# A change to a kernel

A Trainium2 kernel in Tile. Each change is traced through the code before it is run; then its result is given, and at the end why.

## The inputs

From the reference program:

~~~python
D_MODEL = 1024
BATCH = 1
SEQ = 512
DEPTH = 2
DEC_BATCH = 8
DEC_SEQ = 16
PAST_LEN = 512
CHUNK = 64
D_MIX = D_MODEL
D_LRU = D_MIX // 4
LRU_HEADS = 4
LRU_BLOCK = D_LRU // LRU_HEADS
CONV_W = 4
LRU_C = 8.0
D_SSM = D_MIX // 4
SSM_GROUP = 16
SSM_GROUPS = D_SSM // SSM_GROUP
SSM_STATE = 64
HEAD_DIM = 64
N_Q_HEADS = (D_MIX // 2) // HEAD_DIM
N_KV_HEADS = 2
GQA_GROUP = N_Q_HEADS // N_KV_HEADS
D_ATT = N_Q_HEADS * HEAD_DIM
D_KV = N_KV_HEADS * HEAD_DIM
WINDOW = 128
BAND_PREV = WINDOW // CHUNK
ROPE_THETA = 10000.0
D_IN = 2 * D_LRU + D_SSM + D_ATT + 2 * D_KV
D_FF = 4 * D_MODEL
RMS_EPS = 1e-6
NEG_INF = -1e30
kernel_name = "hybrid_rglru_s5_swa_stream_step"
F32 = jnp.float32
~~~

The reference program's inputs, by name, type and shape:

~~~text
x_prompt: float32 [1, 512, 1024]
x_sample: float32 [8, 16, 1024]
cache_conv_a: float32 [2, 8, 3, 256]
state_lru: float32 [2, 8, 256]
state_ssm_re: float32 [2, 8, 16, 64]
state_ssm_im: float32 [2, 8, 16, 64]
cache_k: float32 [2, 8, 128, 2, 64]
cache_v: float32 [2, 8, 128, 2, 64]
norm1: float32 [2, 1024]
w_in: float32 [2, 1024, 1536]
conv_w: float32 [2, 4, 256]
conv_b: float32 [2, 256]
w_rg: float32 [2, 4, 64, 64]
b_rg: float32 [2, 256]
w_ig: float32 [2, 4, 64, 64]
b_ig: float32 [2, 256]
lru_lambda: float32 [2, 256]
ssm_a_re: float32 [2, 16, 64]
ssm_a_im: float32 [2, 16, 64]
ssm_b_re: float32 [2, 16, 64, 16]
ssm_b_im: float32 [2, 16, 64, 16]
ssm_c_re: float32 [2, 16, 16, 64]
ssm_c_im: float32 [2, 16, 16, 64]
ssm_d: float32 [2, 256]
ssm_log_dt: float32 [2, 16]
w_glu: float32 [2, 256, 256]
b_glu: float32 [2, 256]
attn_sinks: float32 [2, 8]
w_out: float32 [2, 1024, 1024]
norm2: float32 [2, 1024]
w_up: float32 [2, 1024, 4096]
w_down: float32 [2, 4096, 1024]
norm_f: float32 [1024]
~~~

## The kernel

This version passes the check below. Parts that the changes do not touch are left out, as marked.

~~~python
import math
from contextlib import ExitStack
import numpy as np
import concourse.bass as bass
import concourse.tile as tile
from concourse import mybir
from concourse._compat import with_exitstack
from concourse.masks import make_identity
F32 = mybir.dt.float32
F32R = mybir.dt.float32r
I32 = mybir.dt.int32
AF = mybir.ActivationFunctionType
OP = mybir.AluOpType
AX = mybir.AxisListType
DM = 1024
NG = 320
DEPTH = 2
PAST = 512
_INS = [
    "x_prompt", "x_sample", "cache_conv_a", "state_lru", "state_ssm_re", "state_ssm_im", "cache_k", "cache_v",
    "norm1", "w_in", "conv_w", "conv_b", "w_rg", "b_rg", "w_ig", "b_ig", "lru_lambda",
    "ssm_a_re", "ssm_a_im", "ssm_b_re", "ssm_b_im", "ssm_c_re", "ssm_c_im", "ssm_d", "ssm_log_dt",
    "w_glu", "b_glu", "attn_sinks", "w_out", "norm2", "w_up", "w_down", "norm_f",
]
_OUTS = [
# ... lines 26 to 28 left out
def _rope_tables():
# ... lines 30 to 32 left out
    for g in range(2):
        pos[g, :256] = 256 * g + np.arange(256)
        pos[g, 256:] = PAST + np.tile(np.arange(16), 4)
# ... lines 36 to 41 left out
def _cols(a):
    a = np.asarray(a)
    return a.reshape(-1, 128).T
_SM = ["norm1", "norm2", "conv_w", "conv_b", "b_rg", "b_ig", "lru_lambda", "ssm_d", "b_glu", "norm_f"]
def _layout(inputs):
    I = {n: np.asarray(inputs[n]) for n in _INS}
    A = {}
# ... lines 49 to 51 left out
    def tiles(w):
        return w.reshape(8, 128, -1, 128).transpose(2, 1, 0, 3)
# ... lines 54 to 57 left out
    A["w_in"] = np.stack([tiles(I["w_in"][l][:, ccol]) for l in range(DEPTH)])
# ... lines 59 to 93 left out
    coll = R["coll"].transpose(0, 3, 2, 1).reshape(2, 36, 256)
# ... lines 95 to 104 left out
class Carve:
    def __init__(self, t):
        self.t = t
    def at(self, off, *shape, parts=128):
        n = 1
        for s in shape:
            n *= s
        v = self.t[0:parts, off:off + n]
        if len(shape) == 2:
            v = v.rearrange("p (a b) -> p a b", b=shape[1])
        elif len(shape) == 3:
            v = v.rearrange("p (a b c) -> p a b c", b=shape[1], c=shape[2])
        elif len(shape) == 4:
            v = v.rearrange("p (a b c d) -> p a b c d", b=shape[1], c=shape[2], d=shape[3])
        return v
@with_exitstack
def encoder_kernel(ctx: ExitStack, tc: tile.TileContext, a, o):
    nc = tc.nc
    PE, V, S, G = nc.tensor, nc.vector, nc.scalar, nc.gpsimd
    mm = PE.matmul
    tt = V.tensor_tensor
    act = S.activation
    def gcopy(out, in_):
        return G.tensor_scalar(out, in_, 1.0, 0.0, OP.mult, OP.add)
    def pool(name, bufs, **kw):
        return ctx.enter_context(tc.tile_pool(name=name, bufs=bufs, **kw))
# ... lines 131 to 133 left out
    tp = pool("tp", 1)
    pm = pool("pm", 1, space=bass.MemoryType.PSUM)
    banks = {"mm": 3, "sm": 4, "fin": 1}
    def bank(tag):
        return pm.tile([128, 512], F32, tag=tag, name=tag, bufs=banks[tag])
    def bank3(tag, b, c):
        return bank(tag)[:, 0:b * c].rearrange("p (b c) -> p b c", c=c)
    def transpose(out, in_):
        n = in_.shape[0]
        PE.transpose(out, in_, ident[0:n, 0:n])
    def bigr():
        return big.tile([128, 8, 2, NG], F32R, tag="big", name="bigr")
    def bigf():
        return big.tile([128, 5192], F32, tag="big", name="bigf")
    ident = cst.tile([128, 128], F32, name="ident")
    make_identity(nc, ident)
    ones = cst.tile([128, 1], F32, name="ones")
    G.memset(ones, 1.0 / DM)
    act(cst.tile([128, 1], F32, name="early"), ones, AF.Exp)
    sgn = cst.tile([128, 1], F32, name="sgn")
    G.memset(sgn[0:64], -1.0)
    G.memset(sgn[64:128], 1.0)
    msg = cst.tile([128, 1], F32, name="msg")
    G.memset(msg[0:64], 1.0)
    G.memset(msg[64:128], -1.0)
    xT = cst.tile([128, 2, 8, NG], F32, name="xT")
    sm = cst.tile([128, a["sm"].shape[1]], F32, name="sm")
# ... lines 161 to 171 left out
    nskp = cst.tile([128, 2, 4], F32, name="nskp")
    nsks = cst.tile([128, 2], F32, name="nsks")
    hcols = cst.tile([128, 12], F32, name="hcols")
    l2sp = cst.tile([128, 2, 4], F32, name="l2sp")
    Mm = cst.tile([128, 8, 4, 16], F32, name="Mm")
    G.memset(Mm, 0.0)
    tab = cst.tile([128, 3840], F32, name="tab")
    setup = [bigf(), 0]
    def stile(parts, *shape):
        n = 1
        for v in shape:
            n *= v
        v = Carve(setup[0]).at(setup[1], *shape, parts=parts)
        setup[1] += n
        return v
    def dma(out, in_):
        return nc.sync.dma_start(out, in_)
    def wload(src, n):
        raw = wp.tile([128, 4, 128], F32, tag="raw", name="raw", bufs=4)
        dma(raw, src[:, 4 * n:4 * n + 4])
        return raw
    def wunit(src, raws=None):
        out = []
        for n in range(2):
            raw = raws[n] if raws else wload(src, n)
            h = wp.tile([128, 4, 128], F32R, tag="wh", name="wh")
            l = wp.tile([128, 4, 128], F32R, tag="wl", name="wl", bufs=4)
            act(h, raw, AF.Copy)
            tt(l, raw, h.bitcast(F32), OP.subtract)
            out.append((h, l))
        return out
    def wfull(src, raws=None):
        if raws:
            return raws
        l = wp.tile([128, 4, 128], F32R, tag="wl", name="wl", bufs=4).bitcast(F32)
        h = wload(src, 0)
        dma(l, src[:, 4:8])
        return h, l
    class Unit:
        def __init__(self, src, prods, norm=None, full=False, raws=None):
            self.src, self.prods, self.norm, self.full, self.raws = src, prods, norm, full, raws
            self.w = self.mid = None
        def load(self):
            if self.w is None:
                self.w = wfull(self.src, self.raws) if self.full else wunit(self.src, self.raws)
        def half(self, pt, m, n):
            for k in range(4 * n, 4 * n + 4):
                if self.full:
                    mm(pt, lhsT=self.w[n][:, k % 4], rhs=m[:, k], start=k == 0, stop=k == 7)
                else:
                    h, l = self.w[n]
                    mm(pt, lhsT=h[:, k % 4], rhs=m[:, k, 0], start=k == 0, stop=False)
                    mm(pt, lhsT=h[:, k % 4], rhs=m[:, k, 1], start=False, stop=False)
                    mm(pt, lhsT=l[:, k % 4], rhs=m[:, k, 0], start=False, stop=k == 7)
    def stream(items):
        items = list(items)
        units = [i for i in items if isinstance(i, Unit)]
        wait, late = [], []
        def clear(all_=False):
            for f in late:
                f()
            late.clear()
            while wait and (wait[0][0].norm is None or wait[0][0].norm.r is not None):
                unit, evac, pt = wait.pop(0)
                more = evac(pt)
                if more is not None:
                    late.append(more)
        for it in items:
            if not isinstance(it, Unit):
                it()
                continue
            it.load()
            n = units.index(it) + 1
            if n < len(units):
                units[n].load()
            for m, evac in it.prods:
                m = m() if callable(m) else m
                pt = bank("mm")[:, 0:NG]
                for half in range(2):
                    it.half(pt, m, half)
                    if half == 0:
                        if it.mid:
                            it.mid()
                            it.mid = None
                        clear()
                    yield
                wait.append((it, evac, pt))
            it.w = None
        clear()
        clear()
        assert not wait
    def run(*gens):
        for g in gens:
            for _ in g:
                pass
    def weave(steps, n, fill, m):
        done = 0
        for i in range(n):
            next(steps, None)
            while done < (i + 1) * m // n:
                next(fill, None)
                done += 1
    class Norm:
        def __init__(self, g, gain, full=False):
            self.g, self.gain, self.full = g, gain, full
            if full:
                self.h = Carve(bigf()).at(0, 8, NG)
            else:
                self.h = bigr() if gain is not None else None
            self.ss = tp.tile([128, NG], F32, tag="ss", name="ss", bufs=1)
            self.todo, self.r = [], None
        def scaled(self, k):
            x = xT[:, self.g, k]
            if self.full:
                V.tensor_scalar(self.h[:, k], x, self.gain(k), None, OP.mult)
            elif self.gain is not None:
                c = self.gain(k)
                act(self.h[:, k, 0], x, AF.Copy, scale=c)
                V.scalar_tensor_tensor(self.h[:, k, 1], x, c, self.h[:, k, 0].bitcast(F32), OP.mult, OP.subtract)
        def square(self, k):
            x = xT[:, self.g, k]
            if k == 0:
                act(self.ss, x, AF.Square)
            else:
                sq = tp.tile([128, NG], F32, tag="sq", name="sq", bufs=1)
                tail = self.gain is None and k > 5
                if tail:
                    tt(sq, x, x, OP.mult)
                else:
                    act(sq, x, AF.Square)
                if k == 7 and tail:
                    self.todo.append((sq, False, True))
                elif k == 7 or tail:
                    V.scalar_tensor_tensor(self.ss, self.ss, 1e-6 * DM / 128, sq, OP.add, OP.add)
                    self.todo.append((self.ss, True, not tail))
                else:
                    G.tensor_tensor(self.ss, self.ss, sq, OP.add)
        def sums(self, v, start, stop):
            if start:
                self.bank = bank("fin")
            for i, t0 in enumerate((0, 128, 192)):
                mm(self.bank[:, 320 + i:321 + i], lhsT=v[:, t0:t0 + 128], rhs=ones, start=start and i == 0, stop=stop and i == 2)
        def flush(self):
            for t in self.todo:
                self.sums(*t)
            self.todo = []
        def add(self, k):
            self.scaled(k)
            self.square(k)
        def rsqrt(self):
            x = self.bank[:, 320:323]
            w = tp.tile([128, 2, 3], F32, tag="rsq", name="rsq", bufs=2)
            wi = tp.tile([128, 3], I32, tag="rsqi", name="rsqi", bufs=2)
# ... lines 325 to 335 left out
        def finish(self):
            with tc.high_priority():
                self.r = self.broadcast(self.rsqrt())
        def broadcast(self, y):
            b = self.bank[:, 0:NG]
            for i, (t0, p0) in enumerate(((0, 0), (128, 0), (256, 64))):
                n = 128 - p0
                mm(b[:, t0:t0 + n], lhsT=y[p0:128, i:i + 1].to_broadcast([n, 128]), rhs=ident[p0:128, p0:128], start=True, stop=True)
            r = tp.tile([128, NG], F32, tag="r", name="r", bufs=2)
            act(r, b, AF.Copy, scale=0.375)
            return r
    def small_prep():
        for n, name in enumerate(("b_rg", "b_ig", "b_glu")):
            V.tensor_scalar(hcols[:, 4 * n:4 * n + 4], cols[:, W[name]:W[name] + 4], 0.5, None, OP.mult)
        V.tensor_scalar(nskp, skp, -1.0, None, OP.mult)
        V.tensor_scalar(nsks, sks, -1.0, None, OP.mult)
# ... lines 352 to 367 left out
    def lru_const():
        lam = cols[:, W["lru_lambda"]:W["lru_lambda"] + 4]
        w = stile(128, 4, 4)
        z, z2, p, mx = (w[:, i] for i in range(4))
        both = stile(128, 2, 36)
        ab, y = both[:, 0, 0:4], both[:, 1, 0:4]
        V.tensor_scalar(mx, lam, -1.0, 0.0, OP.mult, OP.max)
        V.scalar_tensor_tensor(ab, lam, -1.0, lam, OP.mult, OP.min)
        V.tensor_copy(both[:, 0, 4:36], cT[:, 64:96])
        exp_small(both[:, 1], both[:, 0], 36)
        V.tensor_scalar(z, y, 2.0, None, OP.add)
        V.reciprocal(z, z)
        tt(z, z, y, OP.mult)
        tt(z2, z, z, OP.mult)
        V.tensor_scalar(p, z2, 1.0 / 15, 1.0 / 13, OP.mult, OP.add)
        for c in (1.0 / 11, 1.0 / 9, 1.0 / 7, 1.0 / 5, 1.0 / 3, 1.0):
            tt(p, p, z2, OP.mult)
            V.tensor_scalar(p, p, c, None, OP.add)
        tt(p, p, z, OP.mult)
        V.scalar_tensor_tensor(p, p, 2.0, mx, OP.mult, OP.add)
        V.tensor_scalar(l2sp[:, 0], p, -4.0, None, OP.mult)
        V.tensor_scalar(l2sp[:, 1], p, 2.0, None, OP.mult)
        return both[:, 1, 4:36]
    s5s = cst.tile([128, 9, 32], F32, name="s5s")
    AR, AIS, C4, S4, RHO, A4R, A4I, FR, FIS = (s5s[:, i] for i in range(9))
    def s5_small(dt):
        lr, li = cT[:, 0:32], cT[:, 32:64]
        w = stile(128, 13, 32)
        x, mag, th, k, r, ar, c1, sn, ai, den, t1, t2, nr = (w[:, i] for i in range(13))
        tt(x, lr, dt, OP.mult)
        exp_small(mag, x, 32)
        tt(th, li, dt, OP.mult)
        V.tensor_scalar(k, th, 0.15915494309189535, 12582912.0, OP.mult, OP.add)
        V.tensor_scalar(k, k, 12582912.0, None, OP.subtract)
        V.scalar_tensor_tensor(r, k, -6.28125, th, OP.mult, OP.add)
        V.scalar_tensor_tensor(r, k, -1.93500518798828125e-3, r, OP.mult, OP.add)
        V.scalar_tensor_tensor(r, k, -3.0199159819e-7, r, OP.mult, OP.add)
        V.tensor_scalar(r, r, -3.1415925, 3.1415925, OP.max, OP.min)
        act(sn, r, AF.Sin)
        act(ar, r, AF.Abs)
        V.tensor_scalar(ar, ar, -1.0, 1.57079632679, OP.mult, OP.add)
        act(c1, ar, AF.Sin)
        tt(AR, mag, c1, OP.mult)
        tt(ai, mag, sn, OP.mult)
        V.tensor_scalar(AIS, ai, sgn, None, OP.mult)
        tt(den, lr, lr, OP.mult)
        tt(t1, li, li, OP.mult)
        tt(den, den, t1, OP.add)
        V.reciprocal(den, den)
        V.tensor_scalar(nr, AR, -1.0, None, OP.add)
        tt(t1, nr, lr, OP.mult)
        tt(t2, ai, li, OP.mult)
        tt(t1, t1, t2, OP.add)
        tt(FR, t1, den, OP.mult)
        tt(t1, ai, lr, OP.mult)
        tt(t2, nr, li, OP.mult)
        tt(t1, t1, t2, OP.subtract)
        tt(t1, t1, den, OP.mult)
        V.tensor_scalar(FIS, t1, sgn, None, OP.mult)
        for _ in range(2):
            tt(t1, sn, c1, OP.mult)
            tt(t2, sn, sn, OP.mult)
            V.tensor_scalar(c1, t2, -2.0, 1.0, OP.mult, OP.add)
            V.tensor_scalar(sn, t1, 2.0, None, OP.mult)
        V.tensor_copy(C4, c1)
        V.scalar_tensor_tensor(S4, sn, -1.0, sgn.to_broadcast([128, 32]), OP.mult, OP.mult)
        tt(t1, mag, mag, OP.mult)
        tt(RHO, t1, t1, OP.mult)
        tt(A4R, RHO, C4, OP.mult)
        V.scalar_tensor_tensor(A4I, RHO, -1.0, S4, OP.mult, OP.mult)
    def cmul(eng, out, jout, wr, wis, z, jz, tmp, conj=False):
        A, B = (OP.subtract, OP.add) if conj else (OP.add, OP.subtract)
        eng.tensor_tensor(tmp, wis, jz, OP.mult)
        eng.tensor_tensor(out, wr, z, OP.mult)
        eng.tensor_tensor(out, out, tmp, A)
        if jout is not None:
            eng.tensor_tensor(tmp, wis, z, OP.mult)
            eng.tensor_tensor(jout, wr, jz, OP.mult)
            eng.tensor_tensor(jout, jout, tmp, B)
    def s5_const(L, K):
# ... lines 448 to 450 left out
        K["B"] = cst.tile([128, 8, 128], F32, name="Bm")
        K["C"] = cst.tile([128, 16, 4, 16], F32, name="Cm")
# ... lines 453 to 481 left out
        M = K["M"]
# ... lines 483 to 497 left out
        n = 2
        while n < 64:
            h = n // 2
            cm_, sm_ = cos[:, :, n:n + 1], s1[:, :, n:n + 1]
            ch, sh = cos[:, :, h:h + 1], s1[:, :, h:h + 1]
            t1 = tmp[:, :, 0:1]
            e1.tensor_tensor(cm_, ch, ch, OP.mult)
            e1.tensor_tensor(t1, sh, sh, OP.mult)
            e1.tensor_tensor(cm_, cm_, t1, OP.subtract)
            e1.tensor_tensor(sm_, ch, sh, OP.mult)
            e1.tensor_tensor(sm_, sm_, sm_, OP.add)
            m = n - 1
# ... lines 510 to 526 left out
    def layer_small(L, P):
        gg = cst.tile([128, 1024], F32, tag="gg", name="gg")
        dma(gg, a["gg"][L])
        P["bd"] = [gg[:, 256 * n:256 * n + 256].rearrange("p (t c) -> p t c", t=2) for n in range(2)]
        P["wglu"] = gg[:, 512:1024].rearrange("p (k c) -> p k c", k=2)
        P["s0"] = s0v[:, L]
        P["coll"] = cst.tile([128, 2, 36], F32, tag="coll", name="coll")
        P["send"] = cst.tile([128, 144], F32, tag="send", name="send")
        P["S5"] = {}
        yield from s5_const(L, P["S5"])
    def gelu2(eng, out, x):
        w = tp.tile([128, NG], F32, tag="gw", name="gw", bufs=1)
        act(w, x, AF.Square, scale=math.sqrt(0.044715))
        eng.scalar_tensor_tensor(w, w, 1.0, x, OP.add, OP.mult)
        act(w, w, AF.Tanh, scale=0.7978845608028654)
        V.scalar_tensor_tensor(out, w, 1.0, x, OP.add, OP.mult)
    class Proj:
        pass
    def in_alloc(q):
        q.uap = tp.tile([128, 2, 336], F32, tag="uap", name="uap", bufs=1)
        q.ub = tp.tile([128, 2, NG], F32, tag="ub", name="ub", bufs=2)
        q.q = tp.tile([128, 4, 256], F32, tag="q", name="q", bufs=2)
        q.qS = tp.tile([128, 4, 4, 16], F32, tag="qS", name="qS", bufs=2)
        q.ga = tp.tile([128, 2, NG], F32, tag="ga", name="ga", bufs=1)
        q.kS = tp.tile([128, 64], F32, tag="kS", name="kS", bufs=1)
        q.vS = tp.tile([128, 64], F32, tag="vS", name="vS", bufs=1)
    def in_evac(L, P, g, q, kind, i, pt):
        r = q.r
        early = q.early[kind] if kind in q.early else 0
        if kind == "ub" and i < early:
            act(q.ub[:, i], pt, AF.Copy)
            G.tensor_tensor(q.ub[:, i], q.ub[:, i], r, OP.mult)
        elif kind == "ua" and i < early:
            u = q.uap[:, i]
            v = u[:, 259:335].rearrange("p (b t) -> p b t", t=19)[:, :, 3:19]
            act(u[:, 3:259], pt[:, 0:256], AF.Copy)
            act(v, pt[:, 256:320].rearrange("p (b t) -> p b t", t=16), AF.Copy)
            G.tensor_tensor(u[:, 3:259], u[:, 3:259], r[:, 0:256], OP.mult)
            G.tensor_tensor(v, v, r[:, 256:320].rearrange("p (b t) -> p b t", t=16), OP.mult)
        elif kind == "ua":
            u = q.uap[:, i]
            tt(u[:, 3:259], pt[:, 0:256], r[:, 0:256], OP.mult)
            tt(u[:, 259:335].rearrange("p (b t) -> p b t", t=19)[:, :, 3:19],
               pt[:, 256:320].rearrange("p (b t) -> p b t", t=16), r[:, 256:320].rearrange("p (b t) -> p b t", t=16), OP.mult)
        elif kind == "ub":
            tt(q.ub[:, i], pt, r, OP.mult)
        elif kind == "ga":
            t = tp.tile([128, NG], F32, tag="t", name="t", bufs=2)
            tt(t, pt, r, OP.mult)
            gelu2(V, q.ga[:, i], t)
        elif kind == "v":
            vT = tp.tile([128, NG], F32, tag="t", name="t", bufs=2)
            tt(vT, pt, r, OP.mult)
            gcopy(q.vS, vT[:, 256:320])
            def turn():
                b = bank3("sm", 2, 128)
                for j in range(2):
                    transpose(b[:, j], vT[:, 128 * j:128 * j + 128])
                act(kvs[L]["vt"][:, 2 * g:2 * g + 2], b, AF.Copy)
                dma(o["vs"][L, g], q.vS)
                if g == 1:
                    dma(o["vp"][L], kvs[L]["vt"][:, 3])
            return turn
        else:
            sw = tp.tile([128, NG], F32, tag="sw", name="sw", bufs=2)
            for p in range(0, 128, 64):
                act(sw[p:p + 32], pt[p + 32:p + 64], AF.Copy)
                act(sw[p + 32:p + 64], pt[p:p + 32], AF.Copy)
            G.tensor_tensor(sw, sw, q.sinr, OP.mult)
            if kind == "q":
                t = tp.tile([128, NG], F32, tag="t", name="t", bufs=2)
                tt(t, pt, q.cosr, OP.mult)
                tt(q.q[:, i], t[:, 0:256], sw[:, 0:256], OP.add)
                v4 = lambda z: z[:, 256:320].rearrange("p (b t) -> p b t", t=16)
                tt(q.qS[:, :, i], v4(t), v4(sw), OP.add)
            else:
                t = tp.tile([128, NG], F32, tag="t", name="t", bufs=2)
                tt(t, pt, q.cosr, OP.mult)
                tt(kvs[L]["kT"][:, 256 * g:256 * g + 256], t[:, 0:256], sw[:, 0:256], OP.add)
                tt(q.kS, t[:, 256:320], sw[:, 256:320], OP.add)
                dma(o["ks"][L, g], q.kS)
                if g == 1:
                    dma(o["kp"][L], kvs[L]["kT"][:, 384:512])
    kvs = {}
    def in_proj(L, g, norm, q, raws=None):
        w_in = a["w_in"][L]
        units = [("ua", 0), ("ua", 1), ("ub", 0), ("ub", 1), ("k", 0), ("v", 0)]
        units += [("q", i) for i in range(4)] + [("ga", 0), ("ga", 1)]
        def begin():
            if g == 0:
                kvs[L] = {"kT": cst.tile([128, 512], F32, tag="kT", name="kT"), "vt": cst.tile([128, 4, 128], F32, tag="vt", name="vt")}
            in_alloc(q)
            q.early = {"ua": 2, "ub": 2} if L == 0 and g == 0 else {"ua": 2}
        def factors():
            norm.finish()
            q.r = norm.r
            cs = tp.tile([128, 2, NG], F32, tag="cs", name="cs", bufs=1)
            q.cosr, q.sinr = cs[:, 0], cs[:, 1]
            dma(cs, a["rope"][g])
            for t in (q.cosr, q.sinr):
                G.tensor_tensor(t, t, q.r, OP.mult)
        def evac(kind, i):
            def f(pt):
                with tc.high_priority() if norm.full else ExitStack():
                    return in_evac(L, None, g, q, kind, i, pt)
            return f
        items = [Unit(w_in[n], [(lambda: norm.h, evac(kind, i))], norm, norm.full, raws if n == 0 else None)
                 for n, (kind, i) in enumerate(units)]
        items[1].mid, items[2].mid = norm.flush, factors
        return [begin] + items
    def lru(L, P, g, q, mix, c):
        u = q.uap
        LP = 332
        us = u[:, :, 259:335].rearrange("p c (b t) -> p c b t", t=19)
        if g == 0:
            G.memset(u[:, :, 0:3], 0.0)
        else:
            gcopy(u[:, :, 0:3], P["coll"][:, :, 33:36])
        gcopy(us[:, :, :, 0:3], ccT[:, :, 24 * L + 12 * g:24 * L + 12 * g + 12].rearrange("p c (b t) -> p c b t", t=3))
        col = lambda name, n: cols[:, W[name] + n:W[name] + n + 1]
        x2, t2, i2 = (c.at(3200 + 2 * LP * n, 2, LP) for n in range(3))
        for ct in range(2):
            xc, t_, i_ = x2[:, ct], t2[:, ct], i2[:, ct]
            act(xc, u[:, ct, 0:LP], AF.Identity, scale=col("conv_w", 8 * L + ct), bias=col("conv_b", 2 * L + ct))
            for j in range(1, 4):
                V.scalar_tensor_tensor(xc, u[:, ct, j:j + LP], col("conv_w", 8 * L + 2 * j + ct), xc, OP.mult, OP.add)
        for ct in range(2):
            xc, t_, i_ = x2[:, ct], t2[:, ct], i2[:, ct]
            yield
            gcopy(P["coll"][:, ct, 9 + 12 * g:21 + 12 * g].rearrange("p (b t) -> p b t", t=3), us[:, ct, :, 16:19])
            gcopy(P["coll"][:, ct, 33:36], u[:, ct, 256:259])
            for n, dst in enumerate((t_, i_)):
                b = bank("sm")[:, 0:LP]
                mm(b, lhsT=P["bd"][n][:, ct], rhs=xc, start=True, stop=True)
                act(dst, b, AF.Tanh, scale=0.5, bias=hcols[:, 4 * n + 2 * L + ct:4 * n + 2 * L + ct + 1])
            V.scalar_tensor_tensor(i_, i_, 1.0, xc, OP.add, OP.mult)
            a_ = xc
            ns, sp = (l2sp[:, n, 2 * L + ct:2 * L + ct + 1] for n in range(2))
            act(a_, t_, AF.Exp, scale=ns, bias=ns)
            act(t_, t_, AF.Tanh, scale=sp, bias=sp)
        act(t2, t2, AF.Sqrt, scale=0.25)
        V.scalar_tensor_tensor(t2, x2, 1.0, t2, OP.add, OP.mult)
        tt(i2, i2, t2, OP.mult)
        G.memset(x2[:, :, 258:LP:19], 0.0)
        gcopy(i2[:, :, 258:LP:19], ccT[:, :, 48 + 8 * L + 4 * g:48 + 8 * L + 4 * g + 4])
        h = t2
        for ct in range(2):
            init = 0.0 if g == 0 else P["coll"][:, ct, 8:9]
            V.tensor_tensor_scan(h[:, ct], x2[:, ct], i2[:, ct], init, OP.mult, OP.add)
        gcopy(P["coll"][:, :, 8:9], h[:, :, 255:256])
        hs = h[:, :, 256:332].rearrange("p c (b t) -> p c b t", t=19)[:, :, :, 3:19]
        gcopy(P["coll"][:, :, 4 * g:4 * g + 4], hs[:, :, :, 15])
        ov = i2[:, :, 0:NG]
        G.tensor_tensor(ov[:, :, 0:256], h[:, :, 0:256], q.ga[:, :, 0:256], OP.mult)
        G.tensor_tensor(ov[:, :, 256:320].rearrange("p c (b t) -> p c b t", t=16), hs,
                        q.ga[:, :, 256:320].rearrange("p c (b t) -> p c b t", t=16), OP.mult)
        mix = mix()
        act(mix[:, 0:2, 0], ov, AF.Copy, scale=0.5)
        V.scalar_tensor_tensor(mix[:, 0:2, 1], ov, 0.5, mix[:, 0:2, 0].bitcast(F32), OP.mult, OP.subtract)
        if g == 1:
            dma(o["coll"][L], P["coll"])
    def s5(L, P, g, q, mix, c):
        K = P["S5"]
        u = q.ub
        D, J, Us, zz = c.at(0, 16, 80), c.at(1280, 16, 80), c.at(2560, 2, 4, 80), c.at(2560, 2, NG)
        f = lambda t: t.rearrange("p g n -> p (g n)")
        col = lambda name, n: cols[:, W[name] + n:W[name] + n + 1]
        bl, e, je = (tp.tile([128, 16, 5], F32, tag=n, name=n) for n in ("bl", "se", "sj"))
        cts = [(ct, slice(8 * ct, 8 * ct + 8)) for ct in range(2)]
        for ct, gs in cts:
            if ct:
                yield
            u2 = c.at(640 * ct, 8, 4, 16, parts=80)
            b = bank3("sm", 4, 128)[0:80]
            for t in range(4):
                transpose(b[:, t], u[:, ct, t::4])
            act(u2.rearrange("p g t c -> p t g c"), b.rearrange("p t (g c) -> p t g c", c=16), AF.Copy)
        for ct, gs in cts:
            yield
            u2 = c.at(640 * ct, 4, 128, parts=80)
            b = bank3("sm", 4, 80)
            for k in range(4):
                transpose(b[:, k], u2[:, k])
            V.tensor_copy(Us[:, ct], b)
        for ct, gs in cts:
            yield
            d, jz = D[:, gs], J[:, gs]
            bs = [bank3("sm", 4, 80) for r in range(2)]
# ... lines 715 to 728 left out
        for ct, gs in cts:
# ... lines 730 to 740 left out
        for ct, gs in cts:
            yield
            d = D[:, gs]
            y2 = c.at(1280 + 640 * ct, 4, 4, 32, parts=80)
            bs = [bank3("sm", 4, 64)[0:80] for r in range(2)]
            tc2 = lambda t: t.rearrange("p t c -> p (t c)")
            for k in range(4):
                for r, p in enumerate((slice(0, 64), slice(64, 128))):
                    mm(bs[r][:, k], lhsT=Us[p, ct, k], rhs=tc2(K["M"][p, 4 * ct + k]), start=k == 0, stop=False)
            for k in range(4):
                for r in range(2):
                    mm(bs[r][:, k], lhsT=d[:, 2 * k + r], rhs=tc2(K["C"][:, 8 * ct + 2 * k + r]), start=False, stop=k == 3)
            for r, b in enumerate(bs):
                act(y2[:, :, :, 16 * r:16 * r + 16], b.rearrange("p k (t c) -> p t k c", c=16), AF.Copy)
        for ct, gs in cts:
            y2 = c.at(1280 + 640 * ct, 4, 4, 32, parts=80)
            yield
            b = bank3("sm", 4, 80)
            for t in range(4):
                transpose(b[:, t], y2[:, t].rearrange("p k c -> p (k c)"))
            n4 = lambda t: t.rearrange("p (n t) -> p n t", t=4)
            V.scalar_tensor_tensor(n4(zz[:, ct]), n4(u[:, ct]), col("ssm_d", 2 * L + ct), b.rearrange("p t n -> p n t"), OP.mult, OP.add)
            gelu2(V, zz[:, ct], zz[:, ct])
        sl = D[:, :, 63:80:4]
        for h in range(2):
            act(je[64 * h:64 * h + 64], sl[64 - 64 * h:128 - 64 * h], AF.Copy)
        lay = lambda t: t[:, 16 * L:16 * L + 16].unsqueeze(2).to_broadcast([128, 16, 5])
        G.tensor_tensor(e, sl, lay(A4R), OP.mult)
        G.tensor_tensor(je, je, lay(A4I), OP.mult)
        G.tensor_tensor(e, e, je, OP.add)
        G.tensor_tensor(e, e, bl, OP.add)
        gcopy(P["send"][:, 128:144], e[:, :, 0])
        gcopy(P["send"][:, 64 * g:64 * g + 64].rearrange("p (b g) -> p g b", b=4), e[:, :, 1:5])
        sg = c.at(1280, 2, NG)
        yield
        for ct in range(2):
            b = bank("sm")[:, 0:NG]
            for k in range(2):
                mm(b, lhsT=P["wglu"][:, k, 128 * ct:128 * ct + 128], rhs=zz[:, k], start=k == 0, stop=k == 1)
            act(sg[:, ct], b, AF.Tanh, scale=0.25, bias=hcols[:, 8 + 2 * L + ct:9 + 2 * L + ct])
        V.scalar_tensor_tensor(sg, sg, 1.0, zz, OP.add, OP.mult)
        mix = mix()
        act(mix[:, 2:4, 0], sg, AF.Copy, scale=0.25)
        V.scalar_tensor_tensor(mix[:, 2:4, 1], sg, 0.25, mix[:, 2:4, 0].bitcast(F32), OP.mult, OP.subtract)
        if g == 1:
            dma(o["send"][L], P["send"])
    def attention(L, P, g, q, mix, c, cs):
        c, mix = c(), mix()
        kcT, p = c.at(0, 2, 2, 144), [c.at(640 + 288 * n, 2, 144) for n in range(2)]
        vc, pt = c.at(1280, 2, 2, 128), [c.at(640 + 288 * n, 2, 128) for n in range(2)]
        half = [slice(32 * n, 32 * n + 16) for n in range(2)]
        vn, pn = ([c.at(o, 2, 128)[h] for h in half] for o in (1792, 2048))
        sets = [[cs.at(3200 + 640 * n, 2, 320) for n in range(2)], [c.at(640 * n, 2, 320) for n in range(2)]]
        PTs = [c.at(1280 + 512 * n, 2, 256) for n in range(2)]
        kT, vt = kvs[L]["kT"], kvs[L]["vt"]
        def loads():
            for hf in range(2):
                dma(kcT[:, hf, :, 0:128], a["kc"][L, 2 * g + hf])
                dma(vc[:, hf], a["vc"][L, 2 * g + hf])
            gcopy(kcT[:, :, :, 128:144], q.kS.rearrange("p (h b t) -> p h b t", t=16, h=2))
        def own():
            b = bank3("sm", 4, 128)[0:16]
            for hf in range(2):
                for i in range(2):
                    transpose(b[:, 2 * hf + i], q.vS[:, 16 * (2 * hf + i):16 * (2 * hf + i) + 16])
            for hf in range(2):
                V.tensor_copy(vn[hf], b[:, 2 * hf:2 * hf + 2])
        def soft(b, x, sk, nsk, one):
            st4 = tp.tile([128, 5, 4], F32, tag="st4", name="st4", bufs=2)
# ... lines 810 to 829 left out
        def sprobs():
            bs = [bank3("sm", 2, 256) for hf in range(2)]
            for hf, b in enumerate(bs):
                for i in range(2):
                    for kv in range(2):
                        mm(b[64 * kv:64 * kv + 64, i, 0:144], lhsT=q.qS[64 * kv:64 * kv + 64, 2 * hf + i].rearrange("p i t -> p (i t)"),
                           rhs=kcT[64 * kv:64 * kv + 64, hf, i], start=True, stop=True)
            soft([b[:, :, 0:144] for b in bs], p, sks[:, L:L + 1], nsks[:, L:L + 1], True)
        def sturned(hf):
            b = bank3("sm", 4, 128)
            for n in range(2):
                transpose(b[:, n], p[hf][:, n, 0:128])
                transpose(b[0:16, 2 + n], p[hf][:, n, 128:144])
            act(pt[hf], b[:, 0:2], AF.Copy)
            V.tensor_copy(pn[hf], b[0:16, 2:4])
        def svalues(hf):
            b = bank3("sm", 2, 64)
            for n in range(2):
                for own_, (v, w) in enumerate(((vc[:, hf], pt[hf]), (vn[hf], pn[hf]))):
                    for kv in range(2):
                        ps = slice(64 * kv, 64 * kv + 64)
                        mm(b[ps, n], lhsT=v[:, n, ps], rhs=w[:, n, ps], start=own_ == 0, stop=own_ == 1)
            src = b.rearrange("p b (i q) -> p b i q", i=4)
            dst = mix[:, 4:8, :, 256 + 32 * hf:288 + 32 * hf].rearrange("p i h (b q) -> p b i h q", b=2)
            act(dst[:, :, :, 0], src, AF.Copy)
            tt(dst[:, :, :, 1], src, dst[:, :, :, 0].bitcast(F32), OP.subtract)
        def geo(cq):
            j, ch = 2 * g + cq // 2, cq % 2
            cc = 2 * j + ch
            nk = 64 * min(cc + 1, 3)
            return j, ((1,) if j == 0 else (0, 1)), nk, 64 * max(cc - 2, 0), 256 - nk, 64 - 64 * ch
# ... lines 861 to 875 left out
        def turned(cq, kv):
            j, kts, nk, k0, st, w0 = geo(cq)
            b = bank("sm").rearrange("p (t n q) -> p t n q", t=2, n=2)
            for kt in kts:
                for n in range(2):
                    transpose(b[:, kt, n], sets[cq % 2][kv][:, n, w0 + 128 * kt:w0 + 128 * kt + 128])
            t0 = kts[0]
            src = b[:, t0:2].rearrange("p t n q -> p t (n q)")
            if kv == 0:
                act(PTs[kv][:, t0:2], src, AF.Copy)
            else:
                V.tensor_copy(PTs[kv][:, t0:2], src)
        def values(cq):
            j, kts, nk, k0, st, w0 = geo(cq)
            b = bank("sm")[:, 0:256]
            for kv in range(2):
                for kt in kts:
                    mm(b[64 * kv:64 * kv + 64, :], lhsT=vt[:, j - 1 + kt, 64 * kv:64 * kv + 64], rhs=PTs[kv][:, kt],
                       start=kt == kts[0], stop=kt == 1)
            src = b.rearrange("p (i q) -> p i q", i=4)
            q0 = 64 * cq
            act(mix[:, 4:8, 0, q0:q0 + 64], src, AF.Copy)
            tt(mix[:, 4:8, 1, q0:q0 + 64], src, mix[:, 4:8, 0, q0:q0 + 64].bitcast(F32), OP.subtract)
        def turn(cq):
            for kv in range(2):
                turned(cq, kv)
        loads()
        yield
        own()
        yield
        sprobs()
        yield
        probs(0)
        yield
        sturned(0)
        yield
        sturned(1)
        yield
        svalues(0)
        svalues(1)
        yield
        probs(1)
        yield
        for cq in range(4):
            turn(cq)
            yield
            if cq < 2:
                probs(cq + 2)
                yield
            values(cq)
            yield
    TURNS = "ALSSLSSSS" "LAAAAAA" + 5 * "SAA" + "A"
    def mixers(L, P, g, q, out, scratch=None):
        c = Carve(bigf() if scratch is None else scratch)
        mix = []
        def gens(n):
            if not mix:
                mix.append(bigr())
            return mix[0]
        out["mix"] = gens
        ca = []
        def catt():
            if not ca:
                ca.append(Carve(tp.tile([128, 2304], F32, tag="att", name="att")))
            return ca[0]
        G3 = {"L": lru(L, P, g, q, lambda: gens(0), c), "S": s5(L, P, g, q, lambda: gens(0), c),
              "A": attention(L, P, g, q, lambda: gens(0), catt, c)}
        for t in TURNS:
            next(G3[t], None)
            yield
        for v in G3.values():
            assert next(v, "end") == "end"
    def out_tile(L, g, k, pt, norm):
        tt(xT[:, g, k], xT[:, g, k], pt, OP.add)
        if norm is not None:
            norm.add(k)
    def out_proj(L, g, mix, hm):
        def begin():
            hm[g] = Norm(g, lambda k: cols[:, W["norm2"] + 8 * L + k:W["norm2"] + 8 * L + k + 1])
        evac = lambda k: lambda pt: out_tile(L, g, k, pt, hm[g])
        return [begin] + [Unit(a["w_out"][L, k], [(lambda: mix["mix"](0), evac(k))]) for k in range(8)]
    mark = {}
    def up_evac(norm, am, f, pt):
        t = tp.tile([128, NG], F32, tag="t", name="t", bufs=2)
        V.scalar_tensor_tensor(t, pt, 0.0, norm.r, OP.max, OP.mult)
        act(t, t, AF.Square)
        mark["pool"] = gcopy(am[:, f, 0], t)
        mark["dve"] = tt(am[:, f, 1], t, am[:, f, 0].bitcast(F32), OP.subtract)
    def mlp(L, c, gs, hm, nxt=None, norms=None, fresh=()):
        am = {}
        def begin():
            for g in gs:
                am[g] = bigr()
        def up(g, f):
            return (lambda: hm[g].h, lambda pt: up_evac(hm[g], am[g], f, pt))
        def down(g, k):
            def evac(pt):
                if k == 0 and nxt:
                    norms[g] = nxt(g)
                out_tile(L, g, k, pt, norms[g] if nxt else None)
            return (lambda: am[g], evac)
        ups = [Unit(a["w_up"][L, 8 * c + f], [up(g, f) for g in gs], hm[gs[0]] if fresh and f < 3 else None) for f in range(8)]
        items = [begin] + ups + [Unit(a["w_down"][L, c, k], [down(g, k) for g in gs]) for k in range(8)]
        for g in fresh:
            ups[1].mid, ups[2].mid = (lambda g=g: hm[g].flush()), (lambda g=g: hm[g].finish())
        return items
    n1 = lambda L: (lambda k: cols[:, 8 * L + k:8 * L + k + 1])
    norms = {}
    def first(g):
        norms[g] = Norm(g, n1(0), full=g == 0)
        raws = []
        for k in range(0, 8, 2):
            dma(xT[:, g, k:k + 2], a["x"][g, :, k:k + 2])
            if g == 0 and k < 4:
                raws.append(wload(a["w_in"][0, 0], k // 2))
        for k in range(8):
            norms[g].add(k)
        return raws
    def finals(g):
        for k in range(8):
            c = cols[:, W["norm_f"] + k:W["norm_f"] + k + 1]
            act(xT[:, g, k], xT[:, g, k], AF.Copy, scale=c)
        norms[g].finish()
        r = norms[g].r
        b = norms[g].bank[:, 0:NG]
        for k in range(8):
            if k % 3 == 2:
                G.tensor_tensor(xT[:, g, k], xT[:, g, k], r, OP.mult)
            else:
                V.scalar_tensor_tensor(xT[:, g, k], xT[:, g, k], 0.375, b, OP.mult, OP.mult)
            if k % 2:
                dma(o["yT"][g, :, k - 1:k + 1], xT[:, g, k - 1:k + 1])
    ctx.enter_context(tc.manual_schedule(engines={mybir.EngineType.PE}))
    warm = bank("fin")
    for _ in range(12):
        mm(warm[:, 0:128], lhsT=Mm[:, 0:2].rearrange("p a b c -> p (a b c)"), rhs=Mm[:, 0:2].rearrange("p a b c -> p (a b c)"), start=True, stop=True)
    dma(sm[:, 0:80], a["sm"][:, 0:80])
    raws = first(0)
    P = {}
    q, m = [Proj(), Proj()], [{}, {}]
    A = stream(in_proj(0, 0, norms[0], q[0], raws))
    weave(iter(()), 1, A, 2)
    dma(sm[:, 80:], a["sm"][:, 80:])
    small_prep()
    s5_small(lru_const())
    small = layer_small(0, P)
    next(small)
    first(1)
    weave(iter(()), 1, A, 15)
    weave(small, 2, A, 3)
    M = mixers(0, P, 0, q[0], m[0], setup[0])
    weave(M, 9, A, 4)
    run(A)
    for L in range(DEPTH):
        last = L == DEPTH - 1
        A = stream(in_proj(L, 1, norms[1], q[1]))
        weave(M, 23 if L == 0 else 8, A, 16)
        run(M)
        M = mixers(L, P, 1, q[1], m[1])
        weave(M, 9, A, 8)
        run(A)
        hm = {}
        F = stream(out_proj(L, 0, m[0], hm))
        weave(M, 7, F, 16)
        run(F)
        F = stream(mlp(L, 0, (0,), hm, fresh=(0,)))
        weave(M, 16, F, 28)
        run(M, F)
        run(stream(out_proj(L, 1, m[1], hm)))
        run(stream(mlp(L, 0, (1,), hm, fresh=(1,))))
        F = stream(mlp(L, 1, (0, 1), hm))
        weave(iter(()), 1, F, 16)
        if not last:
            P = {}
            small = layer_small(L + 1, P)
            with tc.issue_after(mark["pool"].ins), tc.issue_after(mark["dve"].ins):
                next(small)
        run(F)
        F = stream(mlp(L, 2, (0, 1), hm))
        if not last:
            weave(small, 2, F, 40)
        run(F)
        nxt = (lambda g: Norm(g, None)) if last else (lambda g: Norm(g, n1(L + 1)))
        norms = {}
        F = stream(mlp(L, 3, (0,), hm, nxt, norms))
        if last:
            run(F)
            items = mlp(L, 3, (1,), hm, nxt, norms)
            items[2].mid, items[4].mid = norms[0].flush, lambda: finals(0)
            run(stream(items))
        else:
            run(F)
            q, m = [Proj(), Proj()], [{}, {}]
            A = stream(in_proj(L + 1, 0, norms[0], q[0]))
            weave(iter(()), 1, A, 14)
            M = mixers(L + 1, P, 0, q[0], m[0])
            weave(M, 9, A, 10)
            run(A)
            F = stream(mlp(L, 3, (1,), hm, nxt, norms))
            weave(M, 15, F, 32)
            run(F)
    norms[1].flush()
    finals(1)
def _build(arrays):
    import concourse.bacc as bacc
    nc = bacc.Bacc("TRN2", target_bir_lowering=False, num_devices=1)
    a, o = {}, {}
    for name, v in arrays.items():
        a[name] = nc.dram_tensor(name, v.shape, mybir.dt.from_np(v.dtype), kind="ExternalInput").ap()
    for name, shape in _OUTS:
        o[name] = nc.dram_tensor(name, shape, F32, kind="ExternalOutput").ap()
    with tile.TileContext(nc, schedule_with_timeline_sim=True) as tc:
        encoder_kernel(tc, a, o)
    return nc
def kernel(**inputs):
    from concourse.bass_utils import run_bass_kernel_spmd as _run
    arrays = _layout(inputs)
    nc = _build(arrays)
    r = _run(nc, [arrays], core_ids=[0])
    return _returned(r.results[0])
~~~

## The check

Each version is built for the chip and then run in the instruction-level simulator with its race detector on. The run must end, and the outputs must be finite and agree with the reference within bounds. A version can fail by a data race, a semaphore race, a deadlock, NaN or inf, wrong values, a read of memory that it has not written, or a refusal by the build. The simulator fills memory that was never written with NaN and refuses most reads of bytes that still belong to an earlier tile. Tile gives a tile its slot at its first write; tiles of one tag take their slots in the order in which the code first writes them, while other ready work may be reordered; a deadlock over slots is found when the kernel is built. The race detector takes semaphore waits and drains, with what follows from them, as order. Queue order serves between TensorE's matmuls and transposes, except in the row-tile case below; on another engine it does not order a compute instruction's write after an earlier compute instruction's read, whatever the distance. It also counts as data races, when nothing orders them, two engines on one PSUM bank and 32-partition quadrant, reads included; two matmuls from different row tiles of one tiling mode into one bank and quadrant; and two Pool instructions in which different Q7 cores both read or both write the same 16 partitions, the cores being counted from each operand's start partition. A wait on an engine's compute instruction covers its earlier compute instructions. Most reads of SBUF or PSUM bytes last written under another tensor's name are refused, padding included.

## Change 1, to the kernel above

~~~diff
--- before.py
+++ after.py
@@ -264,18 +264,28 @@
         for g in gens:
             for _ in g:
                 pass
-    def weave(steps, n, fill, m):
-        done = 0
-        for i in range(n):
+    def chain(*gens):
+        for g in gens:
+            yield from g
+    def later(f):
+        yield from f()
+    def weave(steps, weights, fill, m):
+        done, w, total = 0, 0, sum(weights)
+        for v in weights:
             next(steps, None)
-            while done < (i + 1) * m // n:
+            w += v
+            while done < int(w * m / total + 1e-6):
                 next(fill, None)
                 done += 1
+    def turns(fill, m):
+        for _ in range(m):
+            next(fill, None)
     class Norm:
         def __init__(self, g, gain, full=False):
             self.g, self.gain, self.full = g, gain, full
             if full:
-                self.h = Carve(bigf()).at(0, 8, NG)
+                c = Carve(bigf())
+                self.h, self.sq = c.at(0, 8, NG), c.at(8 * NG, 8, NG)
             else:
                 self.h = bigr() if gain is not None else None
             self.ss = tp.tile([128, NG], F32, tag="ss", name="ss", bufs=1)
@@ -290,7 +300,12 @@
                 V.scalar_tensor_tensor(self.h[:, k, 1], x, c, self.h[:, k, 0].bitcast(F32), OP.mult, OP.subtract)
         def square(self, k):
             x = xT[:, self.g, k]
-            if k == 0:
+            if self.full and self.g == 0:
+                act(self.sq[:, k], x, AF.Square)
+                if k == 0:
+                    V.tensor_scalar(self.sq[:, 0], self.sq[:, 0], 1e-6 * DM / 128, None, OP.add)
+                self.todo.append((self.sq[:, k], k == 0, k == 7))
+            elif k == 0:
                 act(self.ss, x, AF.Square)
             else:
                 sq = tp.tile([128, NG], F32, tag="sq", name="sq", bufs=1)
@@ -612,6 +627,7 @@
         w_in = a["w_in"][L]
         units = [("ua", 0), ("ua", 1), ("ub", 0), ("ub", 1), ("k", 0), ("v", 0)]
         units += [("q", i) for i in range(4)] + [("ga", 0), ("ga", 1)]
+        order = (4, 5, 6, 7, 8, 9, 0, 1, 2, 3, 10, 11) if L == 0 and g == 0 else range(12)
         def begin():
             if g == 0:
                 kvs[L] = {"kT": cst.tile([128, 512], F32, tag="kT", name="kT"), "vt": cst.tile([128, 4, 128], F32, tag="vt", name="vt")}
@@ -630,8 +646,7 @@
                 with tc.high_priority() if norm.full else ExitStack():
                     return in_evac(L, None, g, q, kind, i, pt)
             return f
-        items = [Unit(w_in[n], [(lambda: norm.h, evac(kind, i))], norm, norm.full, raws if n == 0 else None)
-                 for n, (kind, i) in enumerate(units)]
+        items = [Unit(w_in[n], [(lambda: norm.h, evac(*units[n]))], norm, norm.full, raws if n == order[0] else None) for n in order]
         items[1].mid, items[2].mid = norm.flush, factors
         return [begin] + items
     def lru(L, P, g, q, mix, c):
@@ -924,7 +939,9 @@
                 yield
             values(cq)
             yield
-    TURNS = "ALSSLSSSS" "LAAAAAA" + 5 * "SAA" + "A"
+    TURNS = {False: "A0 L3 S1 S1 L1 S1 S1 S2 S6 A1 A1 A2 L6 A1 A1 A1 A1 S2 A1 A1 S2 A1 A1 S3 A1 A1 S3 A1 A1 S2 A1 A1".split(),
+             True: "A1 A1 A1 A1 A1 A1 A1 A1 L4 A1 A1 L1 A1 S1 S1 A1 A2 S1 S1 A1 S2 S6 A1 L6 A1 A1 A1 S2 S2 S2 S2 S2".split()}
+    WEIGHTS = {k: [int(t[1:]) for t in v] for k, v in TURNS.items()}
     def mixers(L, P, g, q, out, scratch=None):
         c = Carve(bigf() if scratch is None else scratch)
         mix = []
@@ -940,8 +957,8 @@
             return ca[0]
         G3 = {"L": lru(L, P, g, q, lambda: gens(0), c), "S": s5(L, P, g, q, lambda: gens(0), c),
               "A": attention(L, P, g, q, lambda: gens(0), catt, c)}
-        for t in TURNS:
-            next(G3[t], None)
+        for t in TURNS[scratch is not None]:
+            next(G3[t[0]], None)
             yield
         for v in G3.values():
             assert next(v, "end") == "end"
@@ -982,12 +999,12 @@
     n1 = lambda L: (lambda k: cols[:, 8 * L + k:8 * L + k + 1])
     norms = {}
     def first(g):
-        norms[g] = Norm(g, n1(0), full=g == 0)
+        norms[g] = Norm(g, n1(0), full=True)
         raws = []
         for k in range(0, 8, 2):
             dma(xT[:, g, k:k + 2], a["x"][g, :, k:k + 2])
             if g == 0 and k < 4:
-                raws.append(wload(a["w_in"][0, 0], k // 2))
+                raws.append(wload(a["w_in"][0, 4], k // 2))
         for k in range(8):
             norms[g].add(k)
         return raws
@@ -1014,37 +1031,35 @@
     P = {}
     q, m = [Proj(), Proj()], [{}, {}]
     A = stream(in_proj(0, 0, norms[0], q[0], raws))
-    weave(iter(()), 1, A, 2)
+    turns(A, 2)
     dma(sm[:, 80:], a["sm"][:, 80:])
     small_prep()
     s5_small(lru_const())
     small = layer_small(0, P)
     next(small)
     first(1)
-    weave(iter(()), 1, A, 15)
-    weave(small, 2, A, 3)
+    turns(A, 10)
     M = mixers(0, P, 0, q[0], m[0], setup[0])
-    weave(M, 9, A, 4)
-    run(A)
+    tw = WEIGHTS[True]
+    F = chain(A, stream(in_proj(0, 1, norms[1], q[1])))
+    weave(M, tw[0:9], F, 9)
+    run(small)
+    weave(M, tw[9:], F, 19)
+    tw = WEIGHTS[False]
     for L in range(DEPTH):
         last = L == DEPTH - 1
-        A = stream(in_proj(L, 1, norms[1], q[1]))
-        weave(M, 23 if L == 0 else 8, A, 16)
-        run(M)
+        if L:
+            F = stream(in_proj(L, 1, norms[1], q[1]))
+            turns(F, 10)
         M = mixers(L, P, 1, q[1], m[1])
-        weave(M, 9, A, 8)
-        run(A)
         hm = {}
-        F = stream(out_proj(L, 0, m[0], hm))
-        weave(M, 7, F, 16)
-        run(F)
-        F = stream(mlp(L, 0, (0,), hm, fresh=(0,)))
-        weave(M, 16, F, 28)
+        F = chain(F, stream(out_proj(L, 0, m[0], hm)), later(lambda: stream(mlp(L, 0, (0,), hm, fresh=(0,)))))
+        weave(M, tw, F, 58 if L else 52)
         run(M, F)
         run(stream(out_proj(L, 1, m[1], hm)))
         run(stream(mlp(L, 0, (1,), hm, fresh=(1,))))
         F = stream(mlp(L, 1, (0, 1), hm))
-        weave(iter(()), 1, F, 16)
+        turns(F, 16)
         if not last:
             P = {}
             small = layer_small(L + 1, P)
@@ -1053,7 +1068,7 @@
         run(F)
         F = stream(mlp(L, 2, (0, 1), hm))
         if not last:
-            weave(small, 2, F, 40)
+            weave(small, [1, 1], F, 40)
         run(F)
         nxt = (lambda g: Norm(g, None)) if last else (lambda g: Norm(g, n1(L + 1)))
         norms = {}
@@ -1066,14 +1081,12 @@
         else:
             run(F)
             q, m = [Proj(), Proj()], [{}, {}]
-            A = stream(in_proj(L + 1, 0, norms[0], q[0]))
-            weave(iter(()), 1, A, 14)
+            F = stream(in_proj(L + 1, 0, norms[0], q[0]))
+            turns(F, 10)
             M = mixers(L + 1, P, 0, q[0], m[0])
-            weave(M, 9, A, 10)
-            run(A)
-            F = stream(mlp(L, 3, (1,), hm, nxt, norms))
-            weave(M, 15, F, 32)
-            run(F)
+            F = chain(F, stream(mlp(L, 3, (1,), hm, nxt, norms)))
+            weave(M, tw, F, 46)
+            run(M, F)
     norms[1].flush()
     finals(1)
 def _build(arrays):
~~~

### Trace

1. The hunks, in order.
- `chain`, `later`, `turns` are added, and `weave` now takes weights. This is issue order only.
- `Norm.__init__` with `full` adds `self.sq` at offset 2560 of the same `big` tile.
- `square` for full and g==0 uses eight squares and eight `todo` entries, reaching bank `fin`.
- `in_proj` issues k, v, q before ua, ub for L0 g0. `raws` follows through `w_in[0, 4]`.
- `TURNS` becomes two orders, chosen by `scratch is not None`. `first(1)` becomes full.
- The main loop chains the projection streams.

2. `Norm` space. `h` takes 8*320 = 2560 columns and `sq` another 2560, ending at 5120 of 5192. `self.sq[:, k]` is written by `act` before the sums read it; for k=0 the `V.tensor_scalar` adds the epsilon once before `todo` takes it. Flags are start at k=0, stop at k=7. Every (k, i) matmul lands on one of columns 320..322. Only the very first has `start`, and the others find clear bits and overwrite, then add. The two-entry form for a gain of `None` uses the same flag scheme, and the new one has eight terms with one start. The sum is right.

3. `first(1)` full. With g=1, `square` takes the old `ss` path because of `self.g == 0`. `scaled` writes plain F32 `h[:, k]`, and `Unit.half` reads `m[:, k]` with `self.full`, since `in_proj` passes `norm.full`. `wfull` gives F32 weights. Layouts agree.

4. The unit order for L0 g0. `order[0]` is 4, and the raws come from `a["w_in"][0, 4]`, so weights and evacuation (`units[4]` = k) match. `items[1]` and `items[2]` are the second and third units in issue order, so `flush` then `factors` still precede the first evacuation in `clear`.

5. Does each mixer's input exist in time? Twelve turns precede the mixer, so six units (k, v, q0..q3) are issued. `weave(M, tw[0:9], F, 9)` has weights summing to 12. After the second A, int(2*9/12) = 1 turn has been made, number 13, whose `clear` evacuates q3. `sprobs` is the third A, so `qS` is written. After eight A entries 6 turns are done (turn 18), and turn 17 evacuated ua1, so the L entry finds `uap` full. After nine entries turn 21 has evacuated ub1, before the first S. This closes.

6. Tag `uap`, bufs=1. The g=1 evacuation of ua comes at turn 29, while the third L entry of g=0 still reads the old tile in `gcopy(P["coll"][:, ct, ...], us[:, ct, :, 16:19])`. Those copies need `uap` and `coll` and no later matmul, and only PE has a fixed order, so they may be scheduled ahead. No cycle shows in the printed lines.

7. Generator counts. `attention` yields 8 + 3 + 3 + 2 + 2 = 18 times. The True list has A 8+10 = 18, L 3, S 11. The False list has A 1+3+4+10 = 18, L 3, S 11. The old string also had 18, 3 and 11, so the closing `assert` sees the same counts as before.

8. Do the new orders respect the shared scratch? `lru` uses `c.at(3200 + 2 * LP * n, 2, LP)` with LP = 332: x2 is 3200..3863, t2 3864..4527, i2 4528..5191. `attention` receives that same `c` as `cs`, and `sets[0]` is `cs.at(3200 + 640 * n, 2, 320)`: 3200..3839 and 3840..4479. The two overlap byte for byte. The old string placed the third L (the end of `lru`) before the second A, so `probs(0)` at the fourth A came after `lru` had finished.

9. The True list by hand (layer 0, g=0, scratch `setup[0]`). A entries 1 to 8 run loads, own, sprobs, `probs(0)`, sturned(0), sturned(1), svalues, `probs(1)`. The body of `probs` is left out, but `turned(0, kv)` reads `sets[0][kv]`, so the probabilities of chunk 0 have to be there. Entry 9 is `L4`: before its first yield `lru` runs `act(xc, u[:, ct, 0:LP], AF.Identity, ...)` for both ct, filling 3200..3863. Entry 10 is the ninth A, which starts with `turn(0)`. For cq=0, g=0, `geo` gives kts=(1,) and w0=64, so for kv=0 the transposes read columns 192..319 of each row, at 3392..3519 and 3712..3839. All of these lie inside x2. No line between rewrites `sets[0]`, because the ninth A begins with `turn(0)`.

10. Could the framework separate the two? Both are views of one tile, so Tile orders the accesses in code order: write probs, overwrite with x2, read. That removes a race but keeps the overwritten value. For kv=0 `values(0)` therefore multiplies V by conv outputs in place of probabilities, and the result goes to `mix[:, 4:8, 0, 0:64]`.

11. The reverse direction in the same list. The tenth A runs `probs(2)`, again into `sets[0]` by `cq % 2`, and the next entry, `L1`, then does `mm(b, lhsT=P["bd"][n][:, ct], rhs=xc, ...)` from x2 row 0, now holding attention data. The recurrence of the prompt is spoiled too.

12. The False list (all other mixers): A0, L3, S, S, L1, four S, A1, A1, A2, L6. The fourth A, `probs(0)`, comes before the third L. That L still needs x2, t2 row 0, and for ct=1 x2 row 1 as matmul input. Columns 3200..4479 have gone to `sets[0]`. So `lru` is wrong here as well, on every layer.

13. NaN instead? The swapped data are conv outputs and what should be softmax values. The Exp, Tanh and scan on them stay finite. `act(t2, t2, AF.Sqrt, scale=0.25)` would need a negative input. In the True list t2 is rewritten by `lru` from a Tanh of a non-negative argument. In the False list row 0 holds `sets[0][1]`, whose left-out writer should leave non-negative values. The bytes were all written under the same tile name, so there is no refused read.

14. The remaining places. S uses 0..3199 of `c`, clear of `sets[0]`. `sets[1]` is in the `att` tile. `big` traffic appears no heavier than before: norm h, mix, scratch and a second mix; its buffer count is in left-out lines. `later` delays `mlp(...)` until `hm[0]` exists, since `begin` of `out_proj` has run.

15. Weighing. The overlap of `sets[0]` with x2 and t2 follows from printed offsets and printed order, holds on every schedule, and is ordered by Tile, so no race precedes it. Deadlock over `uap` or `big` is only a possibility, and NaN through Sqrt is a smaller one. The forecast is a run that ends with finite but wrong attention and LRU outputs.

Verdict before the run: it gives wrong values (chance of passing: 4 in 100).

### Result

The version read memory that it had not written, or went out of bounds.

~~~text
RuntimeError: Attempt to read data for sbuf tensor kS_6950 (id: 847) accessed memory that's potentially conflicting with
  - kS_974 (line 566, id: 103)
~~~

## Trying a fix

The message says a read of `kS_6950` met bytes still owned by `kS_974`; both numbers on each line name a tile of tag `kS`, which has one buffer. The numbers' distance makes layer 1, g=0 likely. There `turns(F, 10)` ends with the second half of unit k; `clear` evacuates k only at turn 11. The new list's `A0` runs `loads` first, and its `gcopy` reads `q.kS` unwritten. Layer 1, g=1 has the same slip; layer 0 has made 16 turns. A repair can order `A` after turn 11: `L3` first gives turns 12 and 13. Moving it in the list serves both mixers. The same lists carry the overlap of steps 8 to 12: `lru` must finish outside the life of `sets[0]`, so both are reordered.

~~~diff
--- before.py
+++ after.py
@@ -940,6 +940,6 @@
             values(cq)
             yield
-    TURNS = {False: "A0 L3 S1 S1 L1 S1 S1 S2 S6 A1 A1 A2 L6 A1 A1 A1 A1 S2 A1 A1 S2 A1 A1 S3 A1 A1 S3 A1 A1 S2 A1 A1".split(),
-             True: "A1 A1 A1 A1 A1 A1 A1 A1 L4 A1 A1 L1 A1 S1 S1 A1 A2 S1 S1 A1 S2 S6 A1 L6 A1 A1 A1 S2 S2 S2 S2 S2".split()}
+    TURNS = {False: "L3 A0 S1 S1 L1 S1 S1 S2 S6 A1 A1 L6 A2 A1 A1 A1 A1 S2 A1 A1 S2 A1 A1 S3 A1 A1 S3 A1 A1 S2 A1 A1".split(),
+             True: "A1 A1 A1 A1 A1 A1 A1 A1 A4 L1 L1 S1 S1 S1 S1 S2 S6 L6 A1 A1 A2 A1 A1 A1 A1 A1 A1 S2 S2 S2 S2 S2".split()}
     WEIGHTS = {k: [int(t[1:]) for t in v] for k, v in TURNS.items()}
     def mixers(L, P, g, q, out, scratch=None):
~~~

The False list now loads after k's evacuation and ends `lru` before `probs(0)`. The True list runs `lru` between `turn(0)` and `probs(2)`, when `sets[0]` is free. Counts stay 18, 3 and 11, sums 12, 40 and 52. The third L needs `ga`, evacuated by turn 25: it comes at turns 27, 34, 25 and 30. The risks are left-out lines: scratch of `s5_const`, finished by `run(small)` after attention starts, and the `big` buffer count. They leave a moderately good chance. Chance of passing: 72 in 100.

The patched version gave wrong values.

~~~text
output 0 (1, 512, 1024): relative error 4.248e-01 (under 2e-2 is asked for); farthest at (0, 169, 530): 298.3861389160156 for -540.1697998046875
output 1 (8, 16, 1024): relative error 8.850e-06 (under 2e-2 is asked for); farthest at (0, 12, 128): -22.842100143432617 for -22.866342544555664
output 2 (2, 1, 3, 256): relative error 8.229e-06 (under 2e-2 is asked for); farthest at (1, 0, 1, 44): 0.5559594631195068 for 0.5562043190002441
output 3 (2, 1, 256): relative error 4.449e-02 (under 2e-2 is asked for); farthest at (1, 0, 254): -98.48123168945312 for -106.48812866210938
output 4 (2, 1, 16, 64): relative error 8.880e-02 (under 2e-2 is asked for); farthest at (1, 0, 2, 2): 0.5306878089904785 for -0.18156246840953827
output 5 (2, 1, 16, 64): relative error 7.810e-02 (under 2e-2 is asked for); farthest at (1, 0, 9, 1): 2.1742372512817383 for 1.7568455934524536
[cut]
~~~

### A second try, on top of the first

The stale `kS` read is gone; the first patch fell short on the overlap. The prompt is wrong, farthest at position 169, in chunk 2, while output 1, the samples, agrees at 8.850e-06; the message is cut. The patched True list runs the three L between `turn(0)` and `probs(2)`. For cq=2 `geo` gives nk=192, st=64, w0=64, so `turned` reads columns 64..319, while 192 keys from 64 end at 255. Columns 256..319 have to be zero; the left-out `probs` likely clears them only on the first use of each set. `lru` fills 3200..4479 through x2 and t2 and destroys that padding. So `sets[0]` is in use until `turn(2)`, the fifteenth A, and `lru` must stay wholly outside. Before `probs(0)`, `uap` and `ga` are not ready, so it moves behind.

~~~diff
--- before.py
+++ after.py
@@ -941,5 +941,5 @@
             yield
     TURNS = {False: "L3 A0 S1 S1 L1 S1 S1 S2 S6 A1 A1 L6 A2 A1 A1 A1 A1 S2 A1 A1 S2 A1 A1 S3 A1 A1 S3 A1 A1 S2 A1 A1".split(),
-             True: "A1 A1 A1 A1 A1 A1 A1 A1 A4 L1 L1 S1 S1 S1 S1 S2 S6 L6 A1 A1 A2 A1 A1 A1 A1 A1 A1 S2 S2 S2 S2 S2".split()}
+             True: "A1 A1 A1 A1 A1 A1 A1 A1 A4 A1 A1 A2 A1 A1 A1 L1 L1 S1 S1 L6 S1 S1 S2 S6 A1 A1 A1 S2 S2 S2 S2 S2".split()}
     WEIGHTS = {k: [int(t[1:]) for t in v] for k, v in TURNS.items()}
     def mixers(L, P, g, q, out, scratch=None):
~~~

All of `lru` in the first mixer now follows `turn(2)`, so neither probabilities nor padding of `sets[0]` are overwritten while needed; the False list already ends `lru` before `probs(0)`. Counts stay 18, 3 and 11, sums 12 and 40. The third L comes at turn 26, after `ga` at 25 and before the next `uap` write at 29. What remains is whether `run(small)` writes scratch inside `sets[0]` between its uses, which rests on left-out lines, and a second cause of the prompt's error. Chance of passing: 83 in 100.

The patched version passed the check.

The first try's run reached the comparison of outputs, so the refused `kS` read was gone by then. Between that run and the last one only the True list changed, so the pass bears out its new order. The patched version was not run on a chip. It cures the fault. It gives up loading before the first L in the later mixers and early `lru` work in the first. "when `sets[0]` is free" was false: only chunk 0's probabilities were finished, not the set's use. The zero padding, the layout that `st` implies and its clearing on first use were guesses at the left-out `probs`, which this pass fits without proving.

## Why change 1 failed

The deciding rule, a read refused on bytes still under an earlier tile's name, comes from the message and the stated check. A read issued before its tile's first write has no producer to wait for. The passing kernel was protected by `weave(iter(()), 1, A, 14)` before the layer 1, group 0 mixer, and by 16 turns before the group 1 mixers.

The second fault has another rule: Tile orders conflicting accesses to the same bytes of one tile as the code issues them, and saves no value that a later line still needs. The old string finished `lru` before `probs(0)`, so nothing of it came between two uses of `sets[0]`. A gap between `turn(0)` and `probs(2)` was not enough, as the prompt's wrong values show.

A chip would be harmed by both: stale bytes would serve as the sample keys, and the overwritten columns would enter the prompt's attention.

The trace in hindsight. Step 5 asked whether each mixer's input exists in time, but only for the True list. Its counts there hold. Step 12 quoted "A0, L3, S, S" and looked only at scratch. No step visited `turns(F, 10)` followed by `A0`. Counting two turns per unit, with evacuation one turn later, gives turn 11 against a read after turn 10.

The overlap in steps 8 to 12 is real in the printed offsets and orders. The list of change 1 was never run to a comparison, but the first try, which still put `lru` between two uses of `sets[0]`, gave wrong prompt values with correct samples. The patched version, which differs from it only in the order of the True list, passed.

Step 13's "so there is no refused read" covered only `big` and was false for the kernel. Step 15's forecast of a run that ends was false too: a refused read stops the run before outputs are compared.

Step 6 left the `uap` question open on schedule freedom. The run settles the slots: a deadlock over them is found at the build, and this version got as far as the simulator's refused read.

To carry over. When a change alters how many fill turns precede a woven consumer, count for every call site and every layer the turn that emits each input's evacuation against the consumer's `next` that reads it, a zero-weight first entry included. Where woven generators share scratch, take a buffer as in use from its first write to its last read. A gap between rounds is free only if every byte that the next or a later round reads is rewritten after the gap and before that read.
